# A change to a kernel

A Trainium2 kernel in Tile for eight cores. Each change is traced through the code before it is run; then its result is given, and at the end why.

## The inputs

From the reference program:

~~~python
D_MODEL = 1024
BATCH = 1
SEQ = 1024
DEPTH = 1
N_META = 16
GLA_HEADS = 4
GLA_DK = D_MODEL // 2
GLA_DV = D_MODEL
GLA_DKH = GLA_DK // GLA_HEADS
GLA_DVH = GLA_DV // GLA_HEADS
GLA_RANK = 16
GATE_TAU = 16.0
CHUNK = 64
META_PAD = CHUNK - N_META
CONF_CH = D_MODEL
CONF_K = 31
D_FF = 2816
FFN_K = 3
IN_WIDTHS = (GLA_DK, GLA_DK, GLA_DV, GLA_DV, GLA_RANK, 2 * CONF_CH, D_MODEL, D_MODEL)
N_IN = sum(IN_WIDTHS)
RMS_EPS = 1e-6
LN_EPS = 1e-5
kernel_name = "gla_conformer_gated_hybrid_block"
_drawn_inputs = setup_float32
def setup_float32(seed: int = 0) -> dict:
    key = jax.random.key(0)
    ks = jax.random.split(key, 24)
    nrm = lambda k, shape, s: jax.random.normal(k, shape, jnp.float32) * s
    return {
        "x": nrm(ks[0], (BATCH, SEQ, D_MODEL), 1.0),
        "meta_tokens": nrm(ks[1], (N_META, D_MODEL), 1.0),
        "norm_mix_g": 1.0 + nrm(ks[2], (DEPTH, D_MODEL), 0.02),
        "w_in": nrm(ks[3], (DEPTH, D_MODEL, N_IN), D_MODEL ** -0.5),
        "w_alpha_up": nrm(ks[4], (DEPTH, GLA_RANK, GLA_DK), GLA_RANK ** -0.5),
        "b_alpha": nrm(ks[5], (DEPTH, GLA_DK), 0.1),
        "gla_norm_g": 1.0 + nrm(ks[6], (DEPTH, GLA_DV), 0.02),
        "w_gla_o": nrm(ks[7], (DEPTH, GLA_DV, D_MODEL), GLA_DV ** -0.5),
        "conf_dw_w": nrm(ks[8], (DEPTH, CONF_K, CONF_CH), CONF_K ** -0.5),
        "conf_dw_b": nrm(ks[9], (DEPTH, CONF_CH), 0.02),
        "conf_ln_g": 1.0 + nrm(ks[10], (DEPTH, CONF_CH), 0.02),
        "conf_ln_b": nrm(ks[11], (DEPTH, CONF_CH), 0.02),
        "w_conf_o": nrm(ks[12], (DEPTH, CONF_CH, D_MODEL), CONF_CH ** -0.5),
        "w_out": nrm(ks[13], (DEPTH, D_MODEL, D_MODEL), D_MODEL ** -0.5),
        "norm_ffn_g": 1.0 + nrm(ks[14], (DEPTH, D_MODEL), 0.02),
        "w_up": nrm(ks[15], (DEPTH, D_MODEL, 2 * D_FF), D_MODEL ** -0.5),
        "ffn_dw_w": nrm(ks[16], (DEPTH, FFN_K, D_FF), FFN_K ** -0.5),
        "ffn_dw_b": nrm(ks[17], (DEPTH, D_FF), 0.02),
        "w_down": nrm(ks[18], (DEPTH, D_FF, D_MODEL), D_FF ** -0.5),
        "final_norm_g": 1.0 + nrm(ks[19], (D_MODEL,), 0.02),
    }
def setup_float32(seed=0):
    import zlib
    import numpy as np
    out = dict(_drawn_inputs(seed))
    spreads = {}
    factors = {'norm_mix_g': 3.497,
     'b_alpha': 3.729,
     'gla_norm_g': 8.0,
     'conf_dw_b': 19.407,
     'conf_ln_g': 59.064,
     'conf_ln_b': 64.0,
     'norm_ffn_g': 12.124,
     'ffn_dw_b': 16.78,
     'final_norm_g': 8.046}
    for name, (base, spread) in spreads.items():
        noise = np.random.default_rng([zlib.crc32(name.encode()), seed]).standard_normal(out[name].shape)
        drawn = base * np.exp(spread * noise) if base else spread * noise
        out[name] = __import__('jax').numpy.asarray(drawn.astype(out[name].dtype))
    for name, factor in factors.items():
        out[name] = (out[name] * factor).astype(out[name].dtype)
    return out
def setup_inputs():
    return {k: jnp.asarray(v).astype(jnp.bfloat16) for k, v in setup_float32(0).items()}
~~~

## The kernel

This version passes the check below.

~~~python
import contextlib
import math
import concourse.bass as bass
from concourse import mybir
from concourse.kernels.custom_comms.operand import DstId, remote_transfer
from concourse.kernels.custom_comms.subchip_allgather import plan
from concourse.libnrt import PhysicalAddress, TRN2_NUM_CORES_PER_NODE
BF = mybir.dt.bfloat16
F32 = mybir.dt.float32
AF = mybir.ActivationFunctionType
OP = mybir.AluOpType
PSUM = bass.MemoryType.PSUM
def input_shard_spec():
    return {
        "w_alpha_up": (None, None, ("core_a", "core_b")),
        "b_alpha": (None, ("core_a", "core_b")),
        "conf_dw_w": (None, None, ("core_a", "core_b", "hbm")),
        "conf_dw_b": (None, ("core_a", "core_b", "hbm")),
    }
def kernel(tc, ins, outs):
    nc = tc.nc
    out = outs[0]
    groups = [list(range(8))]
    x = ins["x"][0]
    w_in = ins["w_in"][0]
    KT = 8
    L = 1040
    NT = 130
    HT = 65
    pid = nc.sync.partition_id()
    hd = nc.sync.snap(pid >> 1)
    odd = nc.sync.snap(pid & 1)
    def after(a, b, sync=False, why="order"):
        kind = mybir.DependencyClass.Sync if sync else mybir.DependencyClass.NoSync
        tc.add_manual_dep(a.ins, b.ins.name, mybir.DependencyInfo(kind, mybir.DependencyReason.DATA), reason=why)
    with contextlib.ExitStack() as es:
        const = es.enter_context(tc.tile_pool(name="const", bufs=1))
        work = es.enter_context(tc.tile_pool(name="work", bufs=2))
        wpool = es.enter_context(tc.tile_pool(name="wp", bufs=7))
        pmm = es.enter_context(tc.tile_pool(name="pmm", bufs=4, space=PSUM))
        ptp = es.enter_context(tc.tile_pool(name="ptp", bufs=2, space=PSUM))
        pacc = es.enter_context(tc.tile_pool(name="pacc", bufs=2, space=PSUM))
        dram = es.enter_context(tc.tile_pool(name="dram", bufs=1, space=bass.MemoryType.DRAM))
        def ps_mm(shape, name="mm"):
            return pmm.tile(shape, F32, tag="mm", name=name)
        xo = const.tile([128, 1024], BF, name="xo", tag="xo")
        nc.sync.dma_start(out=xo[:], in_=x[bass.ds(pid * 128, 128), :])
        meta_sb = const.tile([16, 1024], BF, name="meta_sb", tag="mx")
        vec0 = const.tile([8, 128], BF, name="vec0")
        wtps = [const.tile([128, 4, KT, 128], BF, name=f"wtp{h}", tag=f"wtp{h}") for h in range(2)]
        gb = const.tile([128, 2, L], F32, name="gb", tag="gb")
        wdma_tp = []
        held = []
        def tp_w(j, col):
            wt = wtps[j // 4][:, j % 4]
            wdma_tp.append(nc.sync.dma_start(out=wt, in_=w_in[:, bass.ds(col, 128)].rearrange("(k p) c -> p k c", p=128)))
            return wt
        nc.scalar.dma_start(out=vec0[:], in_=ins["norm_mix_g"][0].rearrange("(m p) -> m p", p=128))
        nc.scalar.dma_start(out=meta_sb[:], in_=ins["meta_tokens"][:, :])
        wa = const.tile([128, KT, 32], BF, name="wa")
        nc.vector.memset(wa[:], 0.0)
        nc.sync.dma_start(out=wa[:, :, 0:16], in_=w_in[:, 3072:3088].rearrange("(k p) c -> p k c", p=128))
        wkq = tp_w(0, hd * 128 + odd * 512)
        wv = tp_w(1, pid * 128 + 1024)
        wc2 = tp_w(2, pid * 128 + 3088 + 1024)
        wup = const.tile([128, 128], BF, name="wup")
        nc.vector.memset(wup[:], 0.0)
        for g in range(4):
            nc.sync.dma_start(out=wup[32 * g:32 * g + 16, :], in_=ins["w_alpha_up"][0])
        vec2 = const.tile([2, 128], BF, name="vec2")
        nc.sync.dma_start(out=vec2[0:1, :], in_=ins["b_alpha"][:, :])
        nc.sync.dma_start(out=vec2[1:2, :], in_=ins["conf_dw_b"][:, :])
        wc1 = tp_w(3, pid * 128 + 3088)
        held.append(wdma_tp[-1])
        cwj = const.tile([36, 4, 128], BF, name="cwj")
        nc.vector.memset(cwj[:], 0.0)
        for s in range(4):
            nc.sync.dma_start(out=cwj[5 - s:36 - s, s, :], in_=ins["conf_dw_w"][0])
        wr = tp_w(5, pid * 128 + 2048)
        wgc = tp_w(4, pid * 128 + 6160)
        wgg = tp_w(6, pid * 128 + 5136)
        vecs = const.tile([128, 128], BF, name="vecs")
        nc.vector.memset(vecs[:], 0.0)
        r0 = 0
        for nm, rows in (("gla_norm_g", 8), ("conf_ln_g", 8), ("conf_ln_b", 8),
                         ("norm_ffn_g", 8), ("ffn_dw_w", 66), ("ffn_dw_b", 22)):
            src = ins[nm]
            if nm == "ffn_dw_w":
                src = src[0].rearrange("k (m p) -> (k m) p", p=128)
            else:
                src = src[0].rearrange("(m p) -> m p", p=128)
            nc.sync.dma_start(out=vecs[r0:r0 + rows, :], in_=src)
            r0 += rows
        hal = dram.tile([16, 1024], BF, name="hal")
        nc.sync.dma_start(out=hal[0:2, :], in_=ins["meta_tokens"][14:16, :])
        nc.sync.dma_start(out=hal[2:16, :].rearrange("(j t) d -> j t d", t=2),
                            in_=x[0:896, :].rearrange("(j q) d -> j q d", q=128)[:, 126:128, :])
        ident = const.tile([128, 128], BF, name="ident")
        nc.gpsimd.memset(ident[:], 1.0)
        nc.gpsimd.affine_select(out=ident[:], in_=ident[:], compare_op=OP.is_equal, fill=0.0, base=0,
                                pattern=[[-1, 128]], channel_multiplier=1)
        mhalf = const.tile([128, 8], F32, name="mhalf")
        nc.gpsimd.memset(mhalf[:], -0.5)
        csts = const.tile([128, 3], F32, name="csts")
        eps6, one1, lnq = (csts[:, i:i + 1] for i in range(3))
        nc.gpsimd.memset(lnq[:], -0.5 * math.log(128.0))
        nc.gpsimd.memset(eps6[:], 1e-6)
        nc.gpsimd.memset(one1[:], 1.0)
        tri = const.tile([128, 128], BF, name="tri")
        nc.gpsimd.memset(tri[:], 1.0)
        nc.gpsimd.affine_select(out=tri[:], in_=tri[:], compare_op=OP.is_ge, fill=0.0, base=0,
                                pattern=[[1, 128]], channel_multiplier=-1)
        nc.gpsimd.memset(tri[0:64, 64:128], 0.0)
        resm = const.tile([128, L], BF, name="resm")
        nc.vector.memset(resm[:], 1.0)
        nc.vector.memset(resm[:, 0:1], 0.0)
        nc.vector.memset(resm[:, 16::64], 0.0)
        ones = const.tile([128, 128], BF, name="ones")
        nc.vector.memset(ones[:], 1.0)
        pre6 = nc.scalar.preload_act_table_set("natural_log_exp_and_others")
        wz = const.tile([128, 512], BF, name="wz", tag="aS")
        nc.vector.memset(wz[:], 0.0)
        wzp = ps_mm([128, 512], name="wzp")
        for i in range(9):
            nc.tensor.matmul(wzp[:], lhsT=wz[:, 0:128], rhs=wz[:], start=True, stop=True)
        pv0 = ptp.tile([128, 8], BF, tag="tp", name="pv0")
        nc.tensor.transpose(pv0[:], vec0[:], ident[0:8, 0:8])
        gmix = const.tile([128, 8], F32, name="gmix")
        nc.vector.tensor_copy(gmix[:], pv0[:])
        usend = [const.tile([128, 512], BF, name=f"us{h}") for h in range(2)]
        uX = [const.tile([128, 8, 512], BF, name=f"uX{h}", tag=f"uX{h}") for h in range(2)]
        uM = const.tile([128, KT, 16], BF, name="uM")
        def xtile(src, n, dst):
            ss = work.tile([128, 1], F32, name="ss", bufs=3)
            junk = work.tile([128, 1024], BF, name="junk", bufs=1)
            after(nc.scalar.activation(junk[0:n, :], src, AF.Square, accum_out=ss[0:n, :]), pre6)
            rs = work.tile([128, 1], F32, name="rs", bufs=3)
            after(nc.scalar.activation(rs[0:n, :], ss[0:n, :], AF.Ln, scale=1.0 / 1024, bias=eps6[0:n, :]), pre6)
            after(nc.scalar.activation(rs[0:n, :], rs[0:n, :], AF.Exp, scale=-0.5), pre6)
            xd = work.tile([128, 128], BF, name="xd", bufs=3)
            nc.vector.tensor_scalar(out=xd[0:n, 0:n], in0=ident[0:n, 0:n], scalar1=rs[0:n, :], scalar2=None, op0=OP.mult)
            for h in range(2):
                pt = (ptp, pacc)[h].tile([128, 4, 128], F32, tag=("tp", "acc")[h], name="pt")
                for k in range(4):
                    nc.tensor.matmul(pt[:, k, 0:n], lhsT=src[:, 512 * h + 128 * k:512 * h + 128 * k + 128], rhs=xd[0:n, 0:n],
                                     start=True, stop=True)
                if h == 0 or n == 16:
                    last = nc.vector.tensor_tensor(out=dst[h], in0=pt[:, :, 0:n],
                                                   in1=gmix[:, 4 * h:4 * h + 4].unsqueeze(2).to_broadcast([128, 4, n]), op=OP.mult)
                else:
                    for k in range(4):
                        last = nc.scalar.mul(dst[h][:, k, :], pt[:, k, 0:n], gmix[:, 4 + k:5 + k])
            return last
        def gather(dst, src, name):
            with tc.collective(replica_groups=groups, shared_outs=[dst[:]], sems=1, stream=name) as cc:
                (rsem,) = cc.sems
                inc = cc.remote_dma_broadcast_einops(dst[:], src[:], remote_sem=rsem, repeat="R p f -> S p R f")
                cc.wait_inc(rsem, inc, acquire=[dst[:]])
        def ux(k, r0, r1):
            return uX[k // 4][:, r0:r1, 128 * (k % 4):128 * (k % 4) + 128]
        PIECES = [(0, 400), (400, 384), (784, 256)]
        CH = [(0, 7), (7, 13), (13, 17)]
        kS = const.tile([128, L], BF, name="kS")
        qS = const.tile([128, L], BF, name="qS")
        aS = const.tile([128, L], BF, name="aS", tag="aS")
        gS = gb[:, 0]
        bS = gb[:, 1]
        Eq = const.tile([128, L], BF, name="Eq")
        Ek = const.tile([128, L], BF, name="Ek")
        bm = const.tile([128, 17], F32, name="bm")
        bl = const.tile([128, 17], F32, name="bl")
        T16 = 1.0 / 16.0
        BLK = [(0, 3), (3, 6), (6, 8)]
        def proj(w, pi, m0=0, p=None, hs=(0, 1)):
            if p is None:
                p = ps_mm([128, 512])
            o = 16 - m0 if pi == 0 else 0
            r0, r1 = BLK[pi]
            if pi == 0 and 0 in hs:
                for k in range(KT):
                    nc.tensor.matmul(p[:, 0:o], lhsT=w[:, k, :], rhs=uM[:, k, m0:16], start=(k == 0), stop=(k == KT - 1))
            for h in hs:
                for k in range(4 * h, 4 * h + 4):
                    nc.tensor.matmul(p[:, o:o + 128 * (r1 - r0)], lhsT=w[:, k, :], rhs=ux(k, r0, r1), start=(k == 0), stop=(k == KT - 1))
            return p
        exps = []
        def alpha(pi):
            c0, n = PIECES[pi]
            p = pacc.tile([128, 512], F32, tag="acc", name="pal")
            r0, r1 = BLK[pi]
            o = 16 if pi == 0 else 0
            for lo in ((0, 1) if pi == 0 else (1,)):
                for r in range(2):
                    for g in range(4):
                        k = 4 * r + g
                        nc.tensor.matmul(p[32 * g:32 * g + 32, o:n] if lo else p[32 * g:32 * g + 32, 0:16], lhsT=wa[:, k, :],
                                         rhs=ux(k, r0, r1) if lo else uM[:, k, :], start=(r == 0), stop=(r == 1))
            nc.scalar.copy(aS[:, c0:c0 + n], p[:, 0:n])
        def decay(pi):
            c0, n = PIECES[pi]
            pz = ptp.tile([128, 512], F32, tag="tp", name="pz")
            nc.tensor.matmul(pz[:, 0:n], lhsT=wup[:], rhs=aS[:, c0:c0 + n], start=True, stop=True)
            nc.vector.tensor_scalar(out=gS[:, c0:c0 + n], in0=pz[:, 0:n], scalar1=balpha, scalar2=0.0, op0=OP.add, op1=OP.min)
            ab = work.tile([128, 400], F32, name="ab")
            nc.scalar.activation(ab[:, 0:n], pz[:, 0:n], AF.Abs, bias=balpha)
            after(nc.scalar.activation(ab[:, 0:n], ab[:, 0:n], AF.Exp, scale=-1.0), pre6)
            nc.scalar.activation(ab[:, 0:n], ab[:, 0:n], AF.Ln, bias=one1[:])
            nc.vector.tensor_sub(gS[:, c0:c0 + n], gS[:, c0:c0 + n], ab[:, 0:n])
            nc.vector.tensor_tensor_scan(out=bS[:, c0:c0 + n], data0=resm[:, c0:c0 + n], data1=gS[:, c0:c0 + n], initial=0.0,
                                         op0=OP.mult, op1=OP.add)
            ca, cb = CH[pi]
            e0 = c0
            if pi == 0:
                nc.gpsimd.tensor_copy(bm[:, 0:1], bS[:, 7:8])
                nc.gpsimd.tensor_copy(bl[:, 0:1], bS[:, 15:16])
                ca, e0 = 1, 16
            nch = cb - ca
            nc.gpsimd.tensor_copy(bm[:, ca:cb], bS[:, e0 + 31:e0 + 64 * nch:64])
            nc.gpsimd.tensor_copy(bl[:, ca:cb], bS[:, e0 + 63:e0 + 64 * nch:64])
            eS = gS
            if pi == 0:
                nc.vector.tensor_scalar(out=eS[:, 0:16], in0=bS[:, 0:16], scalar1=bS[:, 7:8], scalar2=None, op0=OP.subtract)
            nc.vector.tensor_tensor(out=eS[:, e0:c0 + n].rearrange("p (c t) -> p c t", t=64),
                                    in0=bS[:, e0:c0 + n].rearrange("p (c t) -> p c t", t=64),
                                    in1=bS[:, e0 + 31:e0 + 64 * nch:64].unsqueeze(2).to_broadcast([128, nch, 64]), op=OP.subtract)
            nc.vector.tensor_scalar(out=eS[:, c0:c0 + n], in0=eS[:, c0:c0 + n], scalar1=640.0, scalar2=-640.0, op0=OP.min, op1=OP.max)
            exps.append(nc.scalar.activation(Eq[:, c0:c0 + n], eS[:, c0:c0 + n], AF.Exp, scale=T16, bias=lnq[:]))
            exps.append(nc.scalar.activation(Ek[:, c0:c0 + n], eS[:, c0:c0 + n], AF.Exp, scale=-T16))
        kqm = const.tile([128, L], BF, name="kqm", tag="snd2")
        kqr = const.tile([128, 2, L], BF, name="kqr", tag="rcv2")
        def keyq(pi, p=None, hs=(0, 1)):
            c0, n = PIECES[pi]
            p = proj(wkq, pi, p=p, hs=hs)
            if 1 in hs:
                nc.scalar.copy(kqm[:, c0:c0 + n], p[:, 0:n])
            return p
        def weigh(pi):
            c0, n = PIECES[pi]
            nc.vector.tensor_mul(kS[:, c0:c0 + n], kqr[:, 1, c0:c0 + n], Ek[:, c0:c0 + n])
            nc.vector.tensor_mul(qS[:, c0:c0 + n], kqr[:, 0, c0:c0 + n], Eq[:, c0:c0 + n])
        def pair_gather():
            NODE = TRN2_NUM_CORES_PER_NODE
            with tc.collective(replica_groups=groups, shared_outs=[kqr[:]], sems=2, stream="kq") as cc:
                arrived, passed = cc.sems
                pinc = cc.remote_sem_update_broadcast(passed).ins.remote_sem_inc()
                for arm in tc.SwitchCoreId([mybir.EngineType.Pool], n=NODE if plan(2, 0) == plan(2, 1) else 4 * NODE):
                    me = plan(2, arm.node_id_4 & 1)[arm.pa.phys]
                    cc.remote_dma_fused([
                        remote_transfer(dst_ids=[DstId(rid=PhysicalAddress.from_phys(w.dst).rid, pnc=PhysicalAddress.from_phys(w.dst).pnc)],
                                        dma_engine_mask=w.engines, remote_sem=arrived.sem, src=kqm[:], dst=kqr[:, me.rank])
                        for w in me.writes])
                cc.wait_inc(arrived, 16, acquire=[kqr[:]])
                cc.wait_inc(passed, pinc, acquire=[kqr[:]])
        v_sb = const.tile([128, 9, 128], BF, name="v_sb")
        def values(a, b):
            p = ps_mm([128, 4, 128])
            for i in range(a, b):
                n = 16 if i == 0 else 128
                for k in range(KT):
                    nc.tensor.matmul(p[0:n, i - a, :], lhsT=uM[:, k, :] if i == 0 else ux(k, i - 1, i)[:, 0, :], rhs=wv[:, k, :],
                                     start=(k == 0), stop=(k == KT - 1))
            nn = 16 if a == 0 else 128
            nc.scalar.copy(v_sb[0:nn, a:b, :], p[0:nn, 0:b - a, :])
        hT = const.tile([128, KT, NT], BF, name="hT")
        sched = es.enter_context(contextlib.ExitStack())
        sched.enter_context(tc.manual_schedule(engines={mybir.EngineType.PE}))
        ulast = xtile(xo[:], 128, [u[:].rearrange("p (k t) -> p k t", k=4) for u in usend])
        for d in held:
            after(d, ulast, sync=True, why="the exchange goes first")
        gather(uX[0], usend[0], "u0")
        gather(uX[1], usend[1], "u1")
        xtile(meta_sb[:], 16, [uM[:, 4 * h:4 * h + 4, :] for h in range(2)])
        pt = ptp.tile([128, 8, 128], BF, tag="tp", name="pt")
        for k in range(KT):
            nc.tensor.transpose(pt[:, k, :], xo[:, 128 * k:128 * k + 128], ident[:])
        nc.vector.tensor_copy(hT[:, :, 2:NT], pt[:])
        for i in range(6):
            nc.tensor.matmul(wzp[:], lhsT=wz[:, 0:128], rhs=wz[:], start=True, stop=True)
        pv2 = ptp.tile([128, 2], BF, tag="tp", name="pv2")
        nc.tensor.transpose(pv2[:], vec2[:], ident[0:2, 0:2])
        v2T = const.tile([128, 2], F32, name="v2T")
        nc.vector.tensor_copy(v2T[:], pv2[:])
        balpha = v2T[:, 0:1]
        cbias = v2T[:, 1:2]
        values(0, 1)
        pk = [keyq(pi, None, (0,)) for pi in range(3)]
        alpha(0)
        alpha(1)
        keyq(0, pk[0], (1,))
        decay(0)
        keyq(1, pk[1], (1,))
        decay(1)
        alpha(2)
        keyq(2, pk[2], (1,))
        pair_gather()
        m32 = const.tile([128, 32], BF, name="m32")
        nc.vector.tensor_add(m32[:], ident[:, 0:32], ident[:, 32:64])
        nc.vector.tensor_add(m32[:], m32[:], ident[:, 64:96])
        nc.vector.tensor_add(m32[:], m32[:], ident[:, 96:128])
        nc.vector.tensor_scalar(out=m32[:], in0=m32[:], scalar1=0.5, scalar2=None, op0=OP.mult)
        cwg = const.tile([36, 4, 4, 32], BF, name="cwg")
        nc.gpsimd.tensor_copy(cwg[:], cwj[:].rearrange("q s (g c) -> q g s c", g=4))
        pw = ptp.tile([128, 4, 36], BF, tag="tp", name="pw")
        for g in range(4):
            nc.tensor.transpose(pw[:, g, :], cwg[:, g, :, :].rearrange("q s c -> q (s c)"), ident[0:36, 0:36])
        wsc = const.tile([128, 4, 36], BF, name="wsc")
        nc.vector.tensor_copy(wsc[:], pw[:])
        Wd = const.tile([128, 4, 36, 32], BF, name="Wd", tag="Wd")
        for g in range(4):
            nc.gpsimd.tensor_tensor(out=Wd[:, g], in0=wsc[:, g, :].unsqueeze(2).to_broadcast([128, 36, 32]),
                                    in1=m32[:].unsqueeze(1).to_broadcast([128, 36, 32]), op=OP.mult)
        values(1, 5)
        decay(2)
        values(5, 9)
        for pi in range(3):
            weigh(pi)
        fs = const.tile([128, 17], F32, name="fs")
        nc.vector.tensor_sub(fs[:], bl[:], bm[:])
        nc.vector.tensor_add(fs[:, 0:16], fs[:, 0:16], bm[:, 1:17])
        exps.append(nc.scalar.activation(fs[:, 0:16], fs[:, 0:16], AF.Exp, scale=T16))
        pre18 = nc.scalar.preload_act_table_set("silu_and_others")
        for e in exps:
            after(pre18, e)
        def act18(*a, **kw):
            i = nc.scalar.activation(*a, **kw)
            after(i, pre18)
            return i
        def cols(i):
            return (0, 16) if i == 0 else (16 + 128 * (i - 1), 128)
        kT = const.tile([128, 9, 128], BF, name="kT")
        scT = const.tile([128, 9, 128], BF, name="scT")
        def scores(a, b):
            nn = 16 if a == 0 else 128
            p = ptp.tile([128, 4, 128], BF, tag="tp", name="kTp")
            for i in range(a, b):
                c0, n = cols(i)
                nc.tensor.transpose(p[0:n, i - a, :], kS[:, c0:c0 + n], ident[:])
            nc.vector.tensor_copy(kT[0:nn, a:b, :], p[0:nn, 0:b - a, :])
            p = ps_mm([128, 4, 128])
            for i in range(a, b):
                c0, n = cols(i)
                nc.tensor.matmul(p[0:n, i - a, 0:n], lhsT=kS[:, c0:c0 + n], rhs=qS[:, c0:c0 + n], start=True, stop=True)
            nc.vector.tensor_tensor(out=scT[0:nn, a:b, 0:nn], in0=p[0:nn, 0:b - a, 0:nn],
                                    in1=tri[0:nn, 0:nn].unsqueeze(1).to_broadcast([nn, b - a, nn]), op=OP.mult)
        G = const.tile([128, L], BF, name="G", tag="th")
        Y = const.tile([128, 4, 268], BF, name="Y")
        nc.vector.memset(Y[:, :, 0:8], 0.0)
        def gated(pi):
            c0, n = PIECES[pi]
            th = work.tile([128, 400], BF, name="thp")
            p2 = proj(wc2, pi)
            act18(th[:, 0:n], p2[:, 0:n], AF.Tanh, scale=0.5)
            p1 = proj(wc1, pi)
            nc.vector.scalar_tensor_tensor(out=G[:, c0:c0 + n], in0=th[:, 0:n], scalar=1.0, in1=p1[:, 0:n], op0=OP.add, op1=OP.mult)
        def phases(c0, c1, copy):
            for g in range(4):
                for s in range(4):
                    copy(Y[32 * s:32 * s + 32, g, 8 + c0 // 4:8 + c1 // 4], G[32 * g:32 * g + 32, c0 + s:c1:4])
        Sp = const.tile([128, 17, 128], BF, name="Sp")
        Wst = [None]
        def state0():
            p0 = ps_mm([128, 128], name="kv0")
            nc.tensor.matmul(p0[:], lhsT=kT[0:16, 0, :], rhs=v_sb[0:16, 0, :], start=True, stop=True)
            Wst[0] = work.tile([128, 128], F32, name="W", bufs=3)
            nc.vector.tensor_copy(Wst[0][:], p0[:])
        def states(grp):
            kv = []
            for half in (0, 1):
                p = pacc.tile([128, 4, 128], F32, tag="acc", name="kv")
                for j in range(4):
                    i = 1 + 4 * grp + j
                    if 2 * i - 1 + half < 16:
                        nc.tensor.matmul(p[:, j, :], lhsT=kT[64 * half:64 * half + 64, i, :],
                                         rhs=v_sb[64 * half:64 * half + 64, i, :], start=True, stop=True)
                kv.append(p)
            for j in range(4):
                for half in (0, 1):
                    W = Wst[0]
                    c = 2 * (1 + 4 * grp + j) - 1 + half
                    nc.scalar.activation(Sp[:, c, :], W[:], AF.Copy, scale=fs[:, c - 1:c])
                    if c < 16:
                        W2 = work.tile([128, 128], F32, name="W", bufs=3)
                        nc.vector.scalar_tensor_tensor(out=W2[:], in0=W[:], scalar=fs[:, c - 1:c], in1=kv[half][:, j, :],
                                                       op0=OP.mult, op1=OP.add)
                        Wst[0] = W2
        snd = [const.tile([128, 8, w * NT], BF, name=f"snd{i}", tag=f"snd{i}") for i, w in enumerate((1, 2, 2))]
        rcv = [const.tile([128, 8, w * NT], BF, name=f"rcv{i}", tag=f"rcv{i}") for i, w in enumerate((1, 2, 2))]
        def a2a(rcv, snd, name):
            with tc.collective(replica_groups=groups, shared_outs=[rcv[:]], sems=1, stream=name) as cc:
                (rsem,) = cc.sems
                inc = cc.remote_dma_broadcast_einops(rcv[:], snd[:], remote_sem=rsem, rearrange="R p S f -> S p R f")
                cc.wait_inc(rsem, inc, acquire=[rcv[:]])
        def gate_proj(w, dst, o, func, scale, pieces=(0, 1, 2)):
            for pi in pieces:
                n = (386, 384, 256)[pi]
                p = proj(w, pi, 14)
                a, b = ((0, 3), (3, 6), (6, 8))[pi]
                lo = 0
                if pi == 0:
                    act18(dst[:, 0, o:o + 2], p[:, 0:2], func, scale=scale)
                    lo = 2
                act18(dst[:, a:b, o + 2:o + NT], p[:, lo:n].rearrange("p (s t) -> p s t", t=128), func, scale=scale)
            if 2 in pieces:
                nc.vector.tensor_copy(dst[:, 1:8, o:o + 2], dst[:, 0:7, o + 128:o + 130])
        alt = []
        gated(0)
        scores(0, 1)
        scores(1, 4)
        gated(1)
        phases(0, 784, lambda o, i: (nc.vector.tensor_copy, nc.scalar.copy)[len(alt) % 3 == 2](o, alt.append(0) or i))
        scores(4, 7)
        gated(2)
        state0()
        states(0)
        phases(784, 1040, nc.scalar.copy)
        scores(7, 9)
        gate_proj(wr, snd[1], NT, AF.Silu, 1.0)
        states(1)
        pv = ptp.tile([128, 128], BF, tag="tp", name="pv")
        nc.tensor.transpose(pv[:], vecs[:], ident[:])
        vT = const.tile([128, 128], F32, name="vT")
        nc.vector.tensor_copy(vT[:], pv[:])
        ggla = vT[:, 0:8]
        lng = vT[:, 8:16]
        lnb = vT[:, 16:24]
        gffn = vT[:, 24:32]
        fw = vT[:, 32:98].rearrange("p (k m) -> p k m", k=3)
        fb = vT[:, 98:120]
        for rhos in ((0, 1), (2,), (3,)):
            p = ps_mm([128, 512])
            lo = 4 if rhos[0] < 2 else 3
            for i, rho in enumerate(rhos):
                for d in range(9):
                    for g in range(4):
                        nc.tensor.matmul(p[32 * g:32 * g + 32, 256 * i:256 * i + 260 - lo], lhsT=Wd[:, g, 4 * d + 3 - rho, :],
                                         rhs=Y[:, g, lo + d:260 + d], start=(d == 0), stop=(d == 8))
            for i, rho in enumerate(rhos):
                o = 256 * i
                if lo == 3:
                    nc.scalar.activation(snd[0][:, 0, rho - 2:rho - 1], p[:, 0:1], AF.Identity, bias=cbias)
                    o = 1
                nc.scalar.activation(snd[0][:, :, 2 + rho:NT:4], p[:, o:o + 256].rearrange("p (s t) -> p s t", t=32),
                                     AF.Identity, bias=cbias)
        nc.scalar.copy(snd[0][:, 1:8, 0:2], snd[0][:, 0:7, 128:130])
        a2a(rcv[0], snd[0], "x0")
        for (a, b) in ((0, 1), (1, 5), (5, 9)):
            p = ps_mm([128, 4, 128])
            for i in range(a, b):
                c0, n = cols(i)
                nc.tensor.matmul(p[:, i - a, 0:n], lhsT=v_sb[0:n, i, :], rhs=scT[0:n, i, 0:n], start=(i == a), stop=(i == 0),
                                 skip_group_check=True)
                if i > 0:
                    for half in (0, 1):
                        c = 1 + 2 * (i - 1) + half
                        nc.tensor.matmul(p[:, i - a, 64 * half:64 * half + 64], lhsT=Sp[:, c, :],
                                         rhs=qS[:, c0 + 64 * half:c0 + 64 * half + 64], start=False, stop=(i == b - 1 and half == 1),
                                         skip_group_check=True)
            if a == 0:
                nc.vector.tensor_copy(snd[1][:, 0, 0:2], p[:, 0, 14:16])
            else:
                (nc.vector.tensor_copy if a == 1 else nc.scalar.copy)(snd[1][:, a - 1:b - 1, 2:NT], p[:])
        nc.vector.tensor_copy(snd[1][:, 1:8, 0:2], snd[1][:, 0:7, 128:130])
        a2a(rcv[1], snd[1], "x1")
        ipow = [None]
        def rstd_sum(sq, groups_of_k, dim, eps):
            G = len(groups_of_k)
            p = ptp.tile([HT, 2, G], F32, tag="tp", name="psum_sq")
            for h, ks in enumerate(groups_of_k):
                for j in range(2):
                    for n_, k in enumerate(ks):
                        nc.tensor.matmul(p[:, j, h:h + 1], lhsT=sq[:, k, HT * j:HT * j + HT], rhs=ones[:, 0:1],
                                         start=(n_ == 0), stop=(n_ == len(ks) - 1))
            st = work.tile([HT, 2, G], F32, name="st")
            nc.vector.tensor_scalar(out=st[:], in0=p[:], scalar1=1.0 / dim, scalar2=eps, op0=OP.mult, op1=OP.add)
            ipow[0] = nc.gpsimd.tensor_tensor(out=st[:], in0=st[:], in1=mhalf[0:HT, 0:2 * G].rearrange("p (j h) -> p j h", j=2), op=OP.pow)
            return st
        def rstd_diag(st, G):
            dg = work.tile([HT, G, 2, HT], BF, name="dg")
            for h in range(G):
                nc.vector.tensor_tensor(out=dg[:, h], in0=ident[0:HT, 0:HT].unsqueeze(1).to_broadcast([HT, 2, HT]),
                                        in1=st[:, :, h:h + 1].to_broadcast([HT, 2, HT]), op=OP.mult)
            return dg
        def rstd_bcast(dg, G, dst):
            for h0 in range(0, G, 2):
                w_ = min(2, G - h0)
                pb = ptp.tile([128, 512], F32, tag="tp", name="pbc")
                for i in range(w_):
                    nc.tensor.matmul(pb[:, NT * i:NT * i + NT], lhsT=ones[0:HT, :], rhs=dg[:, h0 + i].rearrange("p j t -> p (j t)"),
                                     start=True, stop=True)
                nc.vector.tensor_copy(dst[:, h0:h0 + w_, :], pb[:, 0:w_ * NT].rearrange("p (h t) -> p h t", h=w_))
        gate_proj(wgc, snd[2], 0, AF.Tanh, 0.5, (0, 1))
        crv = rcv[0][:]
        p = ps_mm([128, NT])
        for k in range(KT):
            nc.tensor.matmul(p[:], lhsT=ones[:], rhs=crv[:, k, :], start=(k == 0), stop=(k == KT - 1))
        mu = work.tile([128, NT], F32, name="mu")
        nc.vector.tensor_scalar(out=mu[:], in0=p[:], scalar1=1.0 / 1024, scalar2=None, op0=OP.mult)
        cc_ = const.tile([128, KT, NT], BF, name="cc_", tag="Ek")
        nc.vector.tensor_tensor(out=cc_[:], in0=crv, in1=mu[:].unsqueeze(1).to_broadcast([128, KT, NT]), op=OP.subtract)
        sq2 = work.tile([128, KT, NT], BF, name="sq")
        isq2 = nc.vector.tensor_mul(sq2[:], cc_[:], cc_[:])
        rln = work.tile([128, 1, NT], BF, name="rln")
        gate_proj(wgc, snd[2], 0, AF.Tanh, 0.5, (2,))
        gate_proj(wgg, snd[2], NT, AF.Tanh, 0.5, (0,))
        dln = rstd_diag(rstd_sum(sq2, [range(8)], 1024.0, 1e-5), 1)
        gate_proj(wgg, snd[2], NT, AF.Tanh, 0.5, (1,))
        rstd_bcast(dln, 1, rln)
        rrv = rcv[1][:, :, NT:2 * NT]
        rg = const.tile([128, KT, NT], BF, name="rg", tag="Eq")
        irg = nc.gpsimd.tensor_tensor(out=rg[:], in0=rrv, in1=ggla.unsqueeze(2).to_broadcast([128, KT, NT]), op=OP.mult)
        after(irg, ipow[0])
        orv = rcv[1][:, :, 0:NT]
        sq = work.tile([128, KT, NT], BF, name="sq")
        nc.scalar.activation(sq[:], orv, AF.Square)
        z = const.tile([128, KT, NT], BF, name="z", tag="kS")
        sgl = rstd_sum(sq, [(2 * h, 2 * h + 1) for h in range(4)], 256.0, 1e-6)
        gate_proj(wgg, snd[2], NT, AF.Tanh, 0.5, (2,))
        a2a(rcv[2], snd[2], "x2")
        sc_ = const.tile([128, KT, NT], BF, name="sc_", tag="th")
        for q4 in range(2):
            s4 = slice(4 * q4, 4 * q4 + 4)
            lnm = nc.vector.tensor_tensor(out=cc_[:, s4, :], in0=cc_[:, s4, :], in1=rln[:].to_broadcast([128, 4, NT]), op=OP.mult)
            for k in range(4 * q4, 4 * q4 + 4):
                if k < 2:
                    act18(sc_[:, k, :], cc_[:, k, :], AF.Silu, scale=lng[:, k:k + 1], bias=lnb[:, k:k + 1])
                else:
                    lnt = nc.vector.tensor_scalar(out=cc_[:, k, :], in0=cc_[:, k, :], scalar1=lng[:, k:k + 1], scalar2=lnb[:, k:k + 1],
                                            op0=OP.mult, op1=OP.add)
                    if k % 2:
                        act18(sc_[:, k - 1:k + 1, :], cc_[:, k - 1:k + 1, :], AF.Silu)
        after(nc.vector.tensor_mul(z[:], orv, rg[:]), lnt)
        dgl = rstd_diag(sgl, 4)
        wdma = []
        def wload(dst, src, kt, n):
            i = nc.sync.dma_start(out=dst.rearrange("p (k c) -> p k c", k=kt), in_=src.rearrange("(k p) c -> p k c", p=128))
            back = 2 if len(wdma) < 20 else 3
            if len(wdma) >= back:
                after(i, wdma[-back], sync=True, why="pace")
            wdma.append(i)
        def mat1024(src, name, tile=None):
            parts = []
            for h in range(2):
                t = tile[:, 4096 * h:4096 * h + 4096] if tile is not None else wpool.tile([128, 4096], BF, tag="w", name=f"{name}{h}")[:]
                wload(t, src[:, 512 * h:512 * h + 512], 8, 512)
                parts.append(t.rearrange("p (k c) -> p k c", k=8))
            return lambda m, k: parts[m // 4][:, k, 128 * (m % 4):128 * (m % 4) + 128]
        xh = const.tile([2, 1024], BF, name="xh", tag="mx")
        nc.sync.dma_start(out=xh[:], in_=hal[bass.ds(pid * 2, 2), :])
        gfin = const.tile([128, 1024], BF, name="gfin", tag="xo")
        nc.sync.dma_start(out=gfin[:], in_=ins["final_norm_g"].rearrange("(o d) -> o d", o=1).to_broadcast([128, 1024]))
        wco = mat1024(ins["w_conf_o"][0], "wco")
        wo_t = const.tile([128, 8192], BF, name="wo_t", tag="big")
        wo = mat1024(ins["w_gla_o"][0], "wo", wo_t)
        wout = mat1024(ins["w_out"][0], "wout")
        wu = ins["w_up"][0]
        wups = []
        for j in range(11):
            if j == 3:
                t = const.tile([128, 4 * KT * 128], BF, name="wu3", tag="wtp0")[:]
            elif j == 4:
                t = const.tile([128, 4 * L], BF, name="wu4", tag="gb")[:, 0:4096]
            elif j in (5, 6):
                t = const.tile([128, 4096], BF, name=f"wu{j}", tag=f"uX{j - 5}")[:]
            elif j == 7:
                t = const.tile([128, 4 * KT * 128], BF, name="wu7", tag="wtp1")[:]
            else:
                t = wpool.tile([128, 4096], BF, tag="w", name=f"wu{j}")[:]
            wload(t[:, 0:2048], wu[:, 256 * j:256 * j + 256], 8, 256)
            wload(t[:, 2048:4096], wu[:, 2816 + 256 * j:2816 + 256 * j + 256], 8, 256)
            wups.append(t.rearrange("p (h k c) -> p h k c", h=2, k=8))
        wd = ins["w_down"][0]
        wds = []
        for j in range(6):
            kts = 4 if j < 5 else 2
            t = wpool.tile([128, 4096], BF, tag="w", name=f"wd{j}")[:]
            wload(t[:, 0:1024 * kts], wd[512 * j:512 * j + 128 * kts, :], kts, 1024)
            wds.append(t.rearrange("p (k c) -> p k c", k=4))
        pt2 = ptp.tile([128, 8, 2], BF, tag="tp", name="pt2")
        for k in range(KT):
            nc.tensor.transpose(pt2[:, k, :], xh[:, 128 * k:128 * k + 128], ident[0:2, 0:2])
        nc.vector.tensor_copy(hT[:, :, 0:2], pt2[:])
        MG = ((0, 3), (3, 6), (6, 8))
        def big(w, rhs, evac, mg_=MG):
            for (a, b) in mg_:
                p = ps_mm([128, 3, NT])
                for m, k in [(m, k) for k in range(KT) for m in range(a, b)] if a == 0 else [(m, k) for m in range(a, b) for k in range(KT)]:
                            nc.tensor.matmul(p[:, m - a, :], lhsT=w(m, k), rhs=rhs[:, k, :], start=(m == a and k == 0), stop=(k == KT - 1),
                                             skip_group_check=True)
                evac(a, b, p[:, 0:b - a, :])
        tcf = rcv[2][:, :, 0:NT]
        tg = rcv[2][:, :, NT:2 * NT]
        mg = const.tile([128, KT, NT], BF, name="mg", tag="aS")
        def ev_conf(a, b, p):
            nc.vector.scalar_tensor_tensor(out=mg[:, a:b, :], in0=tcf[:, a:b, :], scalar=1.0, in1=p, op0=OP.add, op1=OP.mult)
        big(wco, sc_, ev_conf, MG[:1])
        rog = const.tile([128, 4, NT], BF, name="rog")
        rstd_bcast(dgl, 4, rog)
        nc.vector.tensor_tensor(out=z[:].rearrange("p (h s) t -> p h s t", s=2), in0=z[:].rearrange("p (h s) t -> p h s t", s=2),
                                in1=rog[:].unsqueeze(2).to_broadcast([128, 4, 2, NT]), op=OP.mult)
        big(wco, sc_, ev_conf, MG[1:])
        def ev_gla(a, b, p):
            t = work.tile([128, 3, NT], BF, name="cft")
            nc.vector.scalar_tensor_tensor(out=t[:, 0:b - a, :], in0=tg[:, a:b, :], scalar=1.0, in1=p, op0=OP.add, op1=OP.mult)
            nc.vector.tensor_add(mg[:, a:b, :], mg[:, a:b, :], t[:, 0:b - a, :])
        big(wo, z, ev_gla)
        h1 = const.tile([128, KT, NT], BF, name="h1", tag="qS")
        sq3 = work.tile([128, KT, NT], BF, name="sq")
        hg = const.tile([128, KT, NT], BF, name="hg", tag="Eq")
        def ev_out(a, b, p):
            nc.vector.scalar_tensor_tensor(out=h1[:, a:b, :], in0=p, scalar=0.5, in1=hT[:, a:b, :], op0=OP.mult, op1=OP.add)
            nc.vector.tensor_tensor(out=hg[:, a:b, :], in0=h1[:, a:b, :], in1=gffn[:, a:b].unsqueeze(2).to_broadcast([128, b - a, NT]),
                                    op=OP.mult)
            nc.scalar.activation(sq3[:, a:b, :], h1[:, a:b, :], AF.Square)
        big(wout, mg, ev_out)
        NPRE = 4
        rff = work.tile([128, 1, NT], BF, name="rln")
        u2 = const.tile([128, KT, NT], BF, name="u2", tag="resm")
        def up(m, rhs):
            w = wups[m // 2]
            mm = m % 2
            p = ps_mm([128, 2, NT])
            for ks in ((range(6), range(6, KT)) if m == 0 else (range(KT),)):
                for h in range(2):
                    for k in ks:
                        nc.tensor.matmul(p[:, h, :], lhsT=w[:, h, k, 128 * mm:128 * mm + 128], rhs=rhs[:, k, :],
                                         start=(h == 0 and k == 0), stop=(k == KT - 1), skip_group_check=True)
            return p
        raw = const.tile([128, 8, 2, NT], BF, name="raw", tag="snd1")
        def up_evac(m, rhs):
            p = up(m, rhs)
            nc.scalar.copy(raw[:, m % 8], p[:])
            return raw[:, m % 8]
        pre = [up_evac(0, hg)]
        dff = rstd_diag(rstd_sum(sq3, [range(8)], 1024.0, 1e-6), 1)
        for m in range(1, NPRE - 1):
            pre.append(up_evac(m, hg))
        rstd_bcast(dff, 1, rff)
        pre.append(up_evac(NPRE - 1, hg))
        nc.vector.tensor_tensor(out=u2[:], in0=hg[:], in1=rff[:].to_broadcast([128, KT, NT]), op=OP.mult)
        act = const.tile([128, 22, 128], BF, name="act", tag="Wd")
        for m in range(22):
            if m < NPRE:
                p = work.tile([128, 2, NT], BF, name="pn")
                nc.vector.tensor_tensor(out=p[:], in0=pre[m], in1=rff[:].to_broadcast([128, 2, NT]), op=OP.mult)
            else:
                p = up_evac(m, u2)
            t = work.tile([128, 128], F32, name="fft", bufs=3)
            nc.vector.tensor_scalar(out=t[:], in0=p[:, 0, 2:130], scalar1=fw[:, 2, m:m + 1], scalar2=fb[:, m:m + 1], op0=OP.mult, op1=OP.add)
            nc.vector.scalar_tensor_tensor(out=t[:], in0=p[:, 0, 1:129], scalar=fw[:, 1, m:m + 1], in1=t[:], op0=OP.mult, op1=OP.add)
            nc.vector.scalar_tensor_tensor(out=t[:], in0=p[:, 0, 0:128], scalar=fw[:, 0, m:m + 1], in1=t[:], op0=OP.mult, op1=OP.add)
            sl = work.tile([128, 128], BF, name="ffs", bufs=3)
            act18(sl[:], t[:], AF.Silu)
            (nc.gpsimd if m < 20 else nc.vector).tensor_mul(act[:, m, :], sl[:], p[:, 1, 2:130])
        sel = const.tile([128, 128], BF, name="sel")
        nc.gpsimd.tensor_add(sel[:, 0:64], ident[:, 0:64], ident[:, 64:128])
        nc.gpsimd.tensor_add(sel[:, 64:96], sel[:, 0:32], sel[:, 32:64])
        fin = const.tile([128, 1024], BF, name="fin", tag="kT")
        xg = const.tile([128, 1024], BF, name="xg", tag="scT")
        every = const.tile([128, 8, 1024], BF, name="every", tag="big")
        oview = out[0].rearrange("(r p) d -> p r d", p=128)
        def down(t0, n, pool, tag):
            c = 128 // n
            po = [pool.tile([128, 512], F32, tag=tag, name=f"po{h}") for h in range(2)]
            def part(hs, i0, i1):
                for i in range(i0, i1):
                    for h in hs:
                        for m in range(i * c, min(22, i * c + c)):
                            j = m % c
                            nc.tensor.matmul(po[h][n * j:n * j + n, :], lhsT=act[:, m, t0:t0 + n],
                                             rhs=wds[m // 4][:, m % 4, 512 * h:512 * h + 512],
                                             start=(m < c), stop=(m + c >= 22), skip_group_check=True)
            return po, part, -(-22 // c)
        def merge(t0, n, po, h):
            s = slice(t0, t0 + n)
            pb = work.tile([128, 512], BF, name="pb", bufs=2)
            nc.scalar.copy(pb[:], po[h][:])
            p = ptp.tile([128, 512], F32, tag="tp", name="pf")
            for k in range(4):
                nc.tensor.matmul(p[s, 128 * k:128 * k + 128], lhsT=h1[:, 4 * h + k, 2 + t0:2 + t0 + n], rhs=ident[:],
                                 start=(k == 0), stop=False, skip_group_check=True)
            return s, pb, p
        def merge2(n, spp):
            s, pb, p = spp
            nc.tensor.matmul(p[s, :], lhsT=sel[:, 0:64] if n == 64 else sel[:, 64:96], rhs=pb[:], start=False, stop=True,
                             skip_group_check=True)
            return p
        def square(s, p, h, sf):
            junk = work.tile([128, 1024], BF, name="junk", bufs=1)
            nc.scalar.activation(junk[s, 512 * h:512 * h + 512], p[s, :], AF.Square, scale=1.0 / 32, accum_out=sf[s, h:h + 1])
        def weight(s, p, h):
            return nc.vector.tensor_mul(xg[s, 512 * h:512 * h + 512], p[s, :], gfin[s, 512 * h:512 * h + 512])
        def finish(ci, s, sf, p1):
            sf1 = work.tile([128, 1], F32, name="sf1")
            isf = nc.vector.tensor_scalar(out=sf1[s, :], in0=sf[s, 0:1], scalar1=sf[s, 1:2], scalar2=1e-6, op0=OP.add, op1=OP.add)
            rf = work.tile([128, 1], F32, name="rf")
            nc.gpsimd.tensor_tensor(out=rf[s, :], in0=sf1[s, :], in1=mhalf[s, 0:1], op=OP.pow)
            after(weight(s, p1, 1), isf)
            ifin = nc.vector.tensor_scalar(out=fin[s, :], in0=xg[s, :], scalar1=rf[s, :], scalar2=None, op0=OP.mult)
            with tc.collective(replica_groups=groups, shared_outs=[every[s]], sems=1, stream=f"out{ci}") as cc:
                (rsem,) = cc.sems
                inc = cc.remote_dma_broadcast_einops(every[s], fin[s, :], remote_sem=rsem, repeat="R p f -> S p R f")
                cc.wait_inc(rsem, inc, acquire=[every[s]])
            stores.append((nc.sync.dma_start(out=oview[s], in_=every[s]), ifin))
        stores = []
        chunks = ((0, 64), (64, 32), (96, 32))
        banks = ((pacc, "acc"), (pmm, "mm"), (pacc, "acc"))
        nxt = down(*chunks[0], *banks[0])
        for ci, (t0, n) in enumerate(chunks):
            po, part, R = nxt
            sf = work.tile([128, 2], F32, name="sf")
            if ci == 0:
                part((0, 1), 0, R - 2)
                part((0,), R - 2, R)
                m0 = merge(t0, n, po, 0)
                part((1,), R - 2, R)
            else:
                part((0,), 2, R)
                m0 = merge(t0, n, po, 0)
                part((1,), 0, R)
            p0 = merge2(n, m0)
            square(m0[0], p0, 0, sf)
            weight(m0[0], p0, 0)
            m1 = merge(t0, n, po, 1)
            if ci < 2:
                nxt = down(*chunks[ci + 1], *banks[ci + 1])
                nxt[1]((0,), 0, 2)
            p1 = merge2(n, m1)
            square(m1[0], p1, 1, sf)
            finish(ci, m0[0], sf, p1)
        after(stores[1][0], stores[2][1], sync=True, why="the last exchange goes first")
~~~

## The check

Each version is built for the chip and then run in the instruction-level simulator with its race detector on. The run must end, and the outputs must be finite and agree with the reference within bounds. A version can fail by a data race, a semaphore race, a deadlock, NaN or inf, wrong values, a read of memory that it has not written, or a refusal by the build. The simulator fills memory that was never written with NaN and refuses most reads of bytes that still belong to an earlier tile. Tile gives a tile its slot at its first write; tiles of one tag take their slots in the order in which the code first writes them, while other ready work may be reordered; a deadlock over slots is found when the kernel is built.

## Change 1, to the kernel above

~~~diff
--- before.py
+++ after.py
@@ -4,7 +4,18 @@
 from concourse import mybir
 from concourse.kernels.custom_comms.operand import DstId, remote_transfer
 from concourse.kernels.custom_comms.subchip_allgather import plan
-from concourse.libnrt import PhysicalAddress, TRN2_NUM_CORES_PER_NODE
+from concourse.libnrt import PhysicalAddress, TRN2_NUM_CORES_PER_NODE, get_dma_mask_from_physical, logical_to_physical_core_id
+def gather_plan(node_id_4):
+    phys_of = [logical_to_physical_core_id(lg, node_id_4, trn_type="TRN2") for lg in range(TRN2_NUM_CORES_PER_NODE)]
+    progs = [None] * len(phys_of)
+    for lg, ps in enumerate(phys_of):
+        pd = phys_of[lg - lg % 8]
+        assert pd // 8 == ps // 8
+        mask = get_dma_mask_from_physical(ps, pd)
+        engines = [e for e in range(16) if mask >> e & 1][:8]
+        assert len(engines) == 8
+        progs[ps] = (lg % 8, pd, sum(1 << e for e in engines))
+    return progs
 BF = mybir.dt.bfloat16
 F32 = mybir.dt.float32
 AF = mybir.ActivationFunctionType
@@ -696,10 +707,18 @@
             nc.gpsimd.tensor_tensor(out=rf[s, :], in0=sf1[s, :], in1=mhalf[s, 0:1], op=OP.pow)
             after(weight(s, p1, 1), isf)
             ifin = nc.vector.tensor_scalar(out=fin[s, :], in0=xg[s, :], scalar1=rf[s, :], scalar2=None, op0=OP.mult)
-            with tc.collective(replica_groups=groups, shared_outs=[every[s]], sems=1, stream=f"out{ci}") as cc:
-                (rsem,) = cc.sems
-                inc = cc.remote_dma_broadcast_einops(every[s], fin[s, :], remote_sem=rsem, repeat="R p f -> S p R f")
-                cc.wait_inc(rsem, inc, acquire=[every[s]])
+            plans = [gather_plan(0), gather_plan(1)]
+            with tc.collective(replica_groups=groups, shared_outs=[every[s]], sems=2, stream=f"out{ci}") as cc:
+                arrived, passed = cc.sems
+                pinc = cc.remote_sem_update_broadcast(passed).ins.remote_sem_inc()
+                for arm in tc.SwitchCoreId([mybir.EngineType.Pool], n=TRN2_NUM_CORES_PER_NODE * (1 if plans[0] == plans[1] else 4)):
+                    rank, pd, engines = plans[arm.node_id_4 & 1][arm.pa.phys]
+                    dst = PhysicalAddress.from_phys(pd)
+                    cc.remote_dma_fused([remote_transfer(dst_ids=[DstId(rid=dst.rid, pnc=dst.pnc)], dma_engine_mask=engines,
+                                                         remote_sem=arrived.sem, src=fin[s, :], dst=every[s, rank])])
+                    if rank == 0:
+                        cc.wait_inc(arrived, 64, acquire=[every[s]])
+                cc.wait_inc(passed, pinc, acquire=[every[s]])
             stores.append((nc.sync.dma_start(out=oview[s], in_=every[s]), ifin))
         stores = []
         chunks = ((0, 64), (64, 32), (96, 32))
@@ -727,4 +746,3 @@
             p1 = merge2(n, m1)
             square(m1[0], p1, 1, sf)
             finish(ci, m0[0], sf, p1)
-        after(stores[1][0], stores[2][1], sync=True, why="the last exchange goes first")
~~~

### Trace

1. The hunks, in the diff's order.
   - Imports, and a new helper `gather_plan`. It builds, per physical core, a triple of rank, physical id of the first core of the group of eight, and a mask of eight DMA engines.
   - In `finish`, the broadcast of `fin[s]` into `every[s]` is replaced. Two semaphores, `arrived` and `passed`, take the place of one, and a `SwitchCoreId` on Pool sends `fin[s, :]` to `every[s, rank]` on core `pd`. `arrived` is waited for only where `rank == 0`. The store `oview[s] <- every[s]` is left as it was.
   - The last `after(stores[1][0], stores[2][1], ...)` is dropped.

2. The helper, by hand. For `lg = 0`, `pd = phys_of[0 - 0]`, so the core sends to itself with rank 0. For `lg = 5`, `pd = phys_of[0]` and the rank is 5. For `lg = 7`, `pd = phys_of[0]` and the rank is 7. Every core of one group names the same destination, the group's rank 0. The two asserts run at build time on tables that are not printed. `progs[ps]` is filled for every `ps` if the mapping is a permutation of the node's cores. The index `arm.pa.phys` and the selector `arm.node_id_4 & 1` match those used by `plan(2, arm.node_id_4 & 1)[arm.pa.phys]` in `pair_gather`.

3. Shapes of the transfer. `every` is `[128, 8, 1024]`, so `every[s, rank]` is `[n, 1024]` with n = 64, 32 and 32. `fin[s, :]` is `[n, 1024]` in the same dtype. Rank is 0 to 7 and stays within the second axis. The row order is kept: `oview` is `(r p) d -> p r d`, and slot r holds rank r's tokens, as in the broadcast form `S p R f`. No placement fault on rank 0.

4. Does 64 match what arrives at rank 0? The Trainium skill's DMA page says that each participating SDMA engine posts its own +1 after its data. The mask has eight engines and eight ranks send, rank 0 to itself included, so 8 × 8 = 64. If fewer arrived, rank 0 would hang; if more could come, the wait would end early. The printed counterpart is `cc.wait_inc(arrived, 16, ...)` in the pair exchange, whose engine lists are inside `plan` and not printed. At 64 every engine of every sender has posted, so no partial arrival can satisfy the wait.

5. Can `arrived` be met by another chunk's increments? Each chunk opens its own collective with `stream=f"out{ci}"` and its own `cc.sems`. On ranks 1 to 7 `arrived` is neither incremented nor waited for, so its value there stays put. How the collective allots or clears semaphores is not shown, and no race follows from the printed lines.

6. Does the switch hang any core? Each core sends its `passed` update before the switch, runs one arm, and waits for `pinc` afterwards. Ranks 1 to 7 wait only for `passed`, which all eight cores send without first waiting on `arrived`. Rank 0 waits for `arrived`, which depends on the seven sends, and none of those depends on rank 0 having finished. No cycle is found.

7. The dropped `after` held store 1 until the `fin` write of chunk 2. Stores touch disjoint row sets: partitions 0–63, 64–95 and 96–127 of `every`, and the same rows in each block of `oview`. The edge carried only an order ("the last exchange goes first"), no protection of data. Its removal exposes no shared bytes.

8. Who writes `every[s]` now, on each core, before the store reads it? The store is `nc.sync.dma_start(out=oview[s], in_=every[s])`, outside the switch, with no condition on the rank. It reads n partitions × 8 slots × 1024 elements on all eight cores.
   - Core with rank 0: eight remote writes fill slots 0 to 7, and the wait for 64 acquires `every[s]`. The read is covered.
   - Core with rank 3: its arm sends its `fin` to `pd`, which is rank 0. No core has rank 3 as its `pd`, so nothing is written into rank 3's own `every`, not even slot 3. It waits for `passed` alone, without `acquire`, and that semaphore announces no data.
   - Core with rank 7: the same.
   Before the change, `remote_dma_broadcast_einops(every[s], fin[s, :], ..., repeat="R p f -> S p R f")` delivered all eight slots to every core, and `cc.wait_inc(rsem, inc, acquire=[every[s]])` ran on all of them. Both went with the removed block, and the reader stayed.

9. What do those bytes hold on ranks 1 to 7? `every = const.tile([128, 8, 1024], BF, name="every", tag="big")` shares the tag `big`, in a pool of `bufs=1`, with `wo_t` of `[128, 8192]` in BF. Both take 16384 bytes per partition, so the slots coincide exactly. `wo_t` was filled by `mat1024(ins["w_gla_o"][0], "wo", wo_t)`. On those seven cores the store therefore reads bytes that still belong to `wo_t`, under the name `every`, which no instruction on or into those cores has written. The simulator refuses such a read.

10. Might some line close this? `shared_outs=[every[s]]` declares a region and moves no data. The wait on `arrived` stands under `if rank == 0:`, and the store has no `tc.If` or arm around it. Whether only one core's output is compared is not printed. That would excuse the values but not the read itself, which happens on each of the seven cores at the first chunk. If such a read were let through, those cores would store finite weight bytes to rows of the output.

11. Remaining places. `plans` is rebuilt in Python for each chunk and costs only build time. `finish` still writes `fin[s]` before the sends, and `fin` is written once per partition range, so no later chunk overwrites a send's source.

12. Weighing. Rank 0's path is sound: 64 increments, right slots, acquired before its store. The fault lies on ranks 1 to 7, is certain on every schedule, and is met at chunk 0's store: a read of `every` where the bytes are still `wo_t`'s. Wrong values on those cores would come only after it. The forecast is a refused read of stale bytes; the doubt is whether stores on cores other than rank 0 are held to that rule.

Verdict before the run: it reads memory that it has not written, or goes out of bounds (chance of passing: 27 in 100).

### Result

The version read memory that it had not written, or went out of bounds.

~~~text
concourse.bass_interp.WorkerFailure: Worker process crashed during simulation: 3 (exit code 1), 4 (exit code 1), 5 (exit code 1)
Worker 3 raised RuntimeError: Attempt to read data for sbuf tensor every_2191 (id: 190) accessed memory that's potentially conflicting with
- wo_t_1300 (line 563, id: 105)
(The other workers' errors are in this exception's `raised`, and on stderr.)
~~~

## Why change 1 failed

Another version passed the same check. Against the failing version:

~~~diff
--- before.py
+++ after.py
@@ -711,15 +711,15 @@
             with tc.collective(replica_groups=groups, shared_outs=[every[s]], sems=2, stream=f"out{ci}") as cc:
                 arrived, passed = cc.sems
                 pinc = cc.remote_sem_update_broadcast(passed).ins.remote_sem_inc()
-                for arm in tc.SwitchCoreId([mybir.EngineType.Pool], n=TRN2_NUM_CORES_PER_NODE * (1 if plans[0] == plans[1] else 4)):
+                for arm in tc.SwitchCoreId([mybir.EngineType.Pool, mybir.EngineType.SP], n=TRN2_NUM_CORES_PER_NODE * (1 if plans[0] == plans[1] else 4)):
                     rank, pd, engines = plans[arm.node_id_4 & 1][arm.pa.phys]
                     dst = PhysicalAddress.from_phys(pd)
                     cc.remote_dma_fused([remote_transfer(dst_ids=[DstId(rid=dst.rid, pnc=dst.pnc)], dma_engine_mask=engines,
                                                          remote_sem=arrived.sem, src=fin[s, :], dst=every[s, rank])])
                     if rank == 0:
                         cc.wait_inc(arrived, 64, acquire=[every[s]])
+                        nc.sync.dma_start(out=oview[s], in_=every[s])
                 cc.wait_inc(passed, pinc, acquire=[every[s]])
-            stores.append((nc.sync.dma_start(out=oview[s], in_=every[s]), ifin))
         stores = []
         chunks = ((0, 64), (64, 32), (96, 32))
         banks = ((pacc, "acc"), (pmm, "mm"), (pacc, "acc"))
~~~

The line `nc.sync.dma_start(out=oview[s], in_=every[s])` stands after the join, so all eight cores run it. In `gather_plan`, `pd = phys_of[lg - lg % 8]` sends every core's `fin[s, :]` to its group's rank 0, so nothing writes `every` on ranks 1 to 7. The removed `repeat="R p f -> S p R f"` broadcast had pushed all eight slots to every core, and its `acquire=[every[s]]` protected the same store.

`every` and `wo_t` share tag `big` in a `bufs=1` pool, each 16384 bytes per partition. On those cores the read meets `wo_t`'s bytes, as worker 3 reports. Workers 3, 4 and 5 crashed; chunk 0's store is the likely one. A wait cannot help: after the join a dependent waits for the largest count of any arm, and the join pads `arrived` to 64 on the others, where no data came.

The rule is the check's: most reads of bytes still belonging to an earlier tile are refused, this store's among them. The repair puts the store under `if rank == 0:` and adds `mybir.EngineType.SP` to the switch. That cures the read: the other seven no longer read `every`.

A chip would store weight bytes into `out` on seven cores (not run). The repaired version passes with no store from those seven, so the check does not need their stores; whether wrong bytes there would do harm is not printed.

The trace in hindsight. The forecast was right. Step 8 decided it, with step 9's 16384 bytes each for `every` and `wo_t`.

Step 5 is false: "`arrived` is neither incremented nor waited for"; the join pads it to 64 on ranks 1 to 7, and the store after the join waits for that. Step 6 is false in the same way: "Ranks 1 to 7 wait only for `passed`". So is step 1's "`arrived` is waited for only where `rank == 0`". Step 6 also says that each core "runs one arm, and waits for `pinc` afterwards", but a `cc.wait_inc` of this form holds no engine itself: later accesses to the buffers in its `acquire` wait. Step 8 is false in "`passed` alone, without `acquire`": the code says `cc.wait_inc(passed, pinc, acquire=[every[s]])`. None changes the outcome.

The result settles step 12's doubt: the read rule holds on other cores. The repaired version passes with the count of 64, which supports step 4. Steps 2 and 4 leaned on unprinted mask and core tables.

To carry over. When an all-core broadcast becomes a gather to one core, check that every later read of the destination runs only on the core that receives the data, since a padded or signal-only wait elsewhere delivers no bytes.
